# A change to a kernel

A Trainium2 kernel in raw Bass. Each change is traced through the code before it is run; then its result is given, and at the end why.

## The inputs

From the reference program:

~~~python
D_MODEL = 1024
BATCH = 1
SEQ = 1024
DEPTH = 1
DEC_BATCH = 1
DEC_SEQ = 32
PAST_LEN = 1024
CHUNK = 64
Q_BLOCK = 128
EPS = 1e-6
GLA_HEADS = 4
GLA_DK = 64
GLA_DV = 128
GLA_LOWRANK = 16
GLA_GATE_NORM = 16.0
FOX_HEADS = 8
FOX_HD = 64
FOX_SCALE = FOX_HD ** -0.5
MIX_WIDTH = GLA_HEADS * GLA_DV + FOX_HEADS * FOX_HD
IN_SIZES = (GLA_HEADS * GLA_DK, GLA_HEADS * GLA_DK, GLA_HEADS * GLA_DV, GLA_HEADS * GLA_DV,
            GLA_LOWRANK, FOX_HEADS * FOX_HD, FOX_HEADS * FOX_HD, FOX_HEADS * FOX_HD, FOX_HEADS)
IN_WIDTH = sum(IN_SIZES)
PEER_HEADS = 8
PEER_NKEYS = 128
PEER_NEXP = PEER_NKEYS * PEER_NKEYS
PEER_DKEY = 256
PEER_TOPK = 16
PEER_BLOCK = 512
kernel_name = 'hybrid_gla_fox_peer_stream_step'
_drawn_inputs = setup_inputs
def setup_inputs(seed: int = 0) -> dict:
    key = jax.random.key(seed)
    ks = jax.random.split(key, 20)
    f32 = jnp.float32
    def nrm(k, shape, scale):
        return scale * jax.random.normal(k, shape, f32)
    return dict(
        x_prompt=nrm(ks[0], (BATCH, SEQ, D_MODEL), 1.0),
        x_sample=nrm(ks[1], (DEC_BATCH, DEC_SEQ, D_MODEL), 1.0),
        cache_fox_k=nrm(ks[2], (DEPTH, DEC_BATCH, PAST_LEN, FOX_HEADS, FOX_HD), 1.0),
        cache_fox_v=nrm(ks[3], (DEPTH, DEC_BATCH, PAST_LEN, FOX_HEADS, FOX_HD), 1.0),
        cache_fox_logf=jax.nn.log_sigmoid(1.0 + jax.random.normal(ks[4], (DEPTH, DEC_BATCH, PAST_LEN, FOX_HEADS), f32)),
        state_gla=nrm(ks[5], (DEPTH, DEC_BATCH, GLA_HEADS, GLA_DK, GLA_DV), 0.5),
        g_norm1=1.0 + nrm(ks[6], (DEPTH, D_MODEL), 0.02),
        w_in=nrm(ks[7], (DEPTH, D_MODEL, IN_WIDTH), D_MODEL ** -0.5),
        w_gla_a2=nrm(ks[8], (DEPTH, GLA_LOWRANK, GLA_HEADS * GLA_DK), GLA_LOWRANK ** -0.5),
        b_gla_a=nrm(ks[9], (DEPTH, GLA_HEADS * GLA_DK), 0.1),
        g_gla_onorm=1.0 + nrm(ks[10], (DEPTH, GLA_DV), 0.02),
        g_fox_qnorm=1.0 + nrm(ks[11], (DEPTH, FOX_HD), 0.02),
        g_fox_knorm=1.0 + nrm(ks[12], (DEPTH, FOX_HD), 0.02),
        b_fox_f=1.0 + nrm(ks[13], (DEPTH, FOX_HEADS), 0.1),
        w_out=nrm(ks[14], (DEPTH, MIX_WIDTH, D_MODEL), MIX_WIDTH ** -0.5),
        g_norm2=1.0 + nrm(ks[15], (DEPTH, D_MODEL), 0.02),
        w_peer_q=nrm(ks[16], (DEPTH, D_MODEL, PEER_HEADS * PEER_DKEY), D_MODEL ** -0.5),
        peer_subkeys=nrm(ks[17], (DEPTH, PEER_HEADS, 2, PEER_NKEYS, PEER_DKEY // 2), (PEER_DKEY // 2) ** -0.5),
        peer_u=nrm(ks[18], (DEPTH, PEER_NEXP, D_MODEL), D_MODEL ** -0.5),
        peer_v=nrm(ks[19], (DEPTH, PEER_NEXP, D_MODEL), PEER_HEADS ** -0.5),
    )
def setup_inputs(seed=0):
    import zlib
    import numpy as np
    out = dict(_drawn_inputs(seed))
    spreads = {}
    factors = {'g_gla_onorm': 2.863, 'g_fox_qnorm': 4.296, 'g_fox_knorm': 3.125, 'g_norm2': 3.511}
    for name, (base, spread) in spreads.items():
        noise = np.random.default_rng([zlib.crc32(name.encode()), seed]).standard_normal(out[name].shape)
        drawn = base * np.exp(spread * noise) if base else spread * noise
        out[name] = __import__('jax').numpy.asarray(drawn.astype(out[name].dtype))
    for name, factor in factors.items():
        out[name] = (out[name] * factor).astype(out[name].dtype)
    return out
~~~

## The kernel

This version passes the check below. Parts that the changes do not touch are left out, as marked.

~~~python
from contextlib import ExitStack
import concourse.bass as bass
from concourse import mybir
F32 = mybir.dt.float32
BF16 = mybir.dt.bfloat16
U32 = mybir.dt.uint32
ALU = mybir.AluOpType
ACT = mybir.ActivationFunctionType
AX = mybir.AxisListType
P = 128
D = 1024
KD = D // P
T = 1024
TILES = T // P
ALL = TILES + 1
S_T = 32
COPIES = P // S_T
# ... lines 18 to 21 left out
FH, FD = 8, 64
# ... lines 23 to 32 left out
PH, NKEY, DKEY, TOPK = 8, 128, 128, 16
SLOTS = PH * TOPK
LEVELS = [64, 32, 16, 8, 4, 2, 1]
# ... lines 36 to 40 left out
def mix_phase(nc, ctx, io, dram, shared):
    def sb(n, s, d=F32):
        return ctx.enter_context(nc.sbuf_tensor(n, s, d))
# ... lines 44 to 47 left out
    ident = sb("ident", [P, P])
# ... lines 49 to 93 left out
    S = sb("gla_state", [GK, GH, GV])
# ... lines 95 to 109 left out
    O = ps("ps_o", [P, GH, GV])
# ... lines 111 to 116 left out
    def sem(n):
        return ctx.enter_context(nc.semaphore(n))
# ... lines 119 to 123 left out
    x_in = [sem(f"x_loaded{b}") for b in range(2)]
# ... lines 125 to 177 left out
    passed = sem("mix_waits_passed")
# ... lines 179 to 183 left out
    def last(sample):
        return S_T if sample else P
    def over_tiles(eng, tile, prompt_done=None):
# ... lines 187 to 196 left out
    def _(sp):
        for dst, src in ((g1[:], dram["g1"]), (ident[:], dram["ident"]),
                         (tri[:], dram["tri"]), (masks[:], dram["masks"]), (wa[:], io["w_gla_a2"][0]),
                         (ba[:], io["b_gla_a"]), (bf[:], io["b_fox_f"].to_broadcast([P, FH])),
                         (gon[:], io["g_gla_onorm"].to_broadcast([P, GV])),
                         (gqk[:, 0, :], io["g_fox_qnorm"].to_broadcast([P, FD])),
                         (gqk[:, 1, :], io["g_fox_knorm"].to_broadcast([P, FD])),
# ... lines 204 to 210 left out
    def _(pool):
        def load(t, b):
            pool.dma_start(xT[b][:].rearrange("p k t -> p (k t)"), dram["xT"][bass.ds(t, 1)].rearrange("o p n -> (o p) n")).then_inc(x_in[b], 16)
            pool.dma_start(xr[b][:], dram["xr"][bass.ds(t, 1)].rearrange("o p n -> (o p) n")).then_inc(x_in[b], 16)
        def stores(t, b, u, sample):
            out = "s" if sample else "p"
            rows = last(sample)
# ... lines 218 to 258 left out
    def _(act):
# ... lines 260 to 310 left out
    def _(pe):
# ... lines 312 to 394 left out
    def _(dve):
        def tile(t, b, u, sample):
# ... lines 397 to 418 left out
            for l in lv:
                half = LEVELS[l]
# ... lines 421 to 438 left out
            for n, l in enumerate(lv):
                half = LEVELS[l]
# ... lines 441 to 460 left out
            rows = fqk[b][:].rearrange("p c (h d) -> p (c h) d", d=FD)
            dve.tensor_tensor(rows, rows, frs[:].unsqueeze(2).to_broadcast([P, 2 * FH, FD]), ALU.mult).then_inc(f_n, 1)
            wait(dve, f_n, t + 1)
            for c in range(2):
                rows = fqk[b][:, c, :].rearrange("p (h d) -> p h d", d=FD)
                dve.tensor_tensor(rows, rows, gqk[:, c, :].unsqueeze(1).to_broadcast([P, FH, FD]), ALU.mult).then_inc(f_g, 1)
            wait(dve, ds_mm, t + 1)
            for h in range(GH):
                dve.scalar_tensor_tensor(out=S[:, h, :], in0=S[:, h, :], scalar=eb[:, h, n_last - 1:n_last], in1=ds_ps[:, h, :],
                                         op0=ALU.mult, op1=ALU.add).then_inc(s_up, 1)
            wait(dve, o_std, t + 1)
            dve.reciprocal(ors[:], ostd[:]).then_inc(o_rs, 1)
            wait(dve, o_rs, t + 1)
            wait(dve, sg, t + 1)
            for h in range(GH):
                dve.scalar_tensor_tensor(out=mixg[b][:, h * GV:(h + 1) * GV], in0=O[:, h, :], scalar=ors[:, h:h + 1],
                                         in1=zg[b][:, h * GV:(h + 1) * GV], op0=ALU.mult, op1=ALU.mult).then_inc(mixd, 1)
        def past():
# ... lines 479 to 483 left out
            dve.tensor_scalar(past_nc[:], C[0:PB * FH, 0:P], past_carry[:], -1.0, ALU.add, ALU.mult).then_inc(past_r, 1)
            dve.wait_ge(c_c, TILES + 1)
            dve.tensor_scalar(carry[:], C[0:FH, 256:257], -1.0, None, ALU.mult).then_inc(past_r, 1)
# ... lines 487 to 497 left out
        for k in range(KD):
            dve.wait_ge(w_ld[k], 16)
            dve.tensor_scalar(w[:, k, :], w[:, k, :], g1[:, k:k + 1], None, ALU.mult).then_inc(w_sc, 1)
        over_tiles(dve, tile, past)
def attend_phase(nc, ctx, io, dram):
    def sb(n, s, d=F32):
        return ctx.enter_context(nc.sbuf_tensor(n, s, d))
    def ps(n, s, d=F32):
        return ctx.enter_context(nc.psum_tensor(n, s, d))
    def sem(n):
        return ctx.enter_context(nc.semaphore(n))
    KA = FD + 1
    w = sb("w_out", [P, KD, D])
    ident = sb("ident_f", [P, P])
# ... lines 512 to 522 left out
    xm = [sb(f"x_mid{b}", [P, D]) for b in range(2)]
# ... lines 524 to 529 left out
    S = [ps("ps_scores0", [P, 1536]), ps("ps_scores1", [P, 1024])]
    Q = [ps(f"ps_quad{b}", [P, 4, P]) for b in range(2)]
    O = ps("ps_fox_o", [P, FH, FD])
# ... lines 533 to 540 left out
    s_mm = sem("scores_done")
    mx = sem("row_max_ready")
    nmx = sem("neg_max_ready")
    ex = sem("probs_ready")
    p_t = sem("prob_quads_transposed")
    p_ev = sem("prob_quads_ready")
# ... lines 547 to 554 left out
    passed = sem("attend_waits_passed")
    CR = 2
# ... lines 557 to 567 left out
    def _(sp):
        sp.dma_start(ident[:], dram["ident"]).then_inc(cst, 16)
# ... lines 570 to 572 left out
        sp.dma_start(v[:, 0:TILES, :], io["p_fox_v"].rearrange("(n p) c -> p n c", p=P)).then_inc(kv_in, 16)
        for t in range(ALL):
            sample = t == TILES
            rows = S_T if sample else P
# ... lines 577 to 581 left out
            if sample:
                sp.wait_ge(pv, quads_before(TILES) + CR)
# ... lines 584 to 587 left out
                sp.dma_start(kT[FD:KA, :, PAST:PAST + S_T], dram["negc"][:, T:T + S_T].rearrange("(o h) t -> o h t", o=1)).then_inc(kv_in, 16)
                sp.dma_start(v[:, 0:PB, :], io["cache_fox_v"].rearrange("(n p) c -> p n c", p=P)).then_inc(kv_in, 16)
                sp.dma_start(v[0:S_T, PB, :], io["s_fox_v"]).then_inc(kv_in, 16)
            k_src = io["s_fox_k"] if sample else io["p_fox_k"][t * P:(t + 1) * P, :]
            sp.dma_start(kr[0:rows, :], k_src).then_inc(t_in, 16)
# ... lines 593 to 597 left out
            if t:
                sp.dma_start(dram["xm"][t - 1], xm[(t - 1) % 2][:]).then_inc(xm_st, 16)
        sp.wait_ge(xm_r, 2 * ALL)
        sp.dma_start(dram["xm"][ALL - 1], xm[(ALL - 1) % 2][:]).then_inc(xm_st, 16)
        sp.wait_ge(xm_st, 16 * ALL)
    @block.gpsimd
    def _(pool):
        pool.sem_inc(q_cp, CR)
        pool.wait_ge(one, 1)
        for t in range(ALL):
            pool.wait_ge(kq_ev, 4 * (t + 1))
            with pool.Fori(0, FH // 2) as hp:
                for b in range(2):
                    g = FH * t + 2 * hp + b
                    pool.wait_ge(s_mm, g - 1 + CR)
                    pool.sem_inc(passed, 1)
                    pool.tensor_copy(qh[b][:], qT[:, bass.ds(2 * hp + b, 1), :].rearrange("k o t -> k (o t)")).then_inc(q_cp, 1)
    @block.scalar
    def _(act):
        act.sem_inc(ex, CR)
        for t in range(ALL):
            rows = S_T if t == TILES else P
            at = PAST if t == TILES else t * P
            for n in range(4):
                act.wait_ge(kq_t, 4 * t + n + 1)
                hs = slice(4 * (n % 2), 4 * (n % 2) + 4)
                if n < 2:
                    act.activation(kT[0:FD, hs, at:at + rows], Q[n % 2][0:FD, :, 0:rows], ACT.Copy).then_inc(kq_ev, 1)
                else:
                    act.wait_ge(q_cp, FH * t + CR)
                    act.activation(qT[0:FD, hs, :], Q[n % 2][0:FD], ACT.Copy, scale=FOX_SCALE).then_inc(kq_ev, 1)
            total = shape(t)[1]
            wait(act, o_n, t)
            with act.Fori(0, FH // 2) as hp:
                for b in range(2):
                    g = FH * t + 2 * hp + b
                    act.wait_ge(nmx, g + 1)
                    act.wait_ge(p_t, quads_before(t) + (2 * hp + b - 1) * quads(t) + CR)
                    act.sem_inc(passed, 1)
                    src = S[0 if t == TILES else b]
                    act.activation(pr[b][:, 0:total], src[:, 0:total], ACT.Exp, bias=nm[b][:],
                                   accum_out=l[:, bass.ds(2 * hp + b, 1)]).then_inc(ex, 1)
            for n in range(2):
                act.wait_ge(mx_t, 2 * t + n + 1)
                wait(act, y_mm, 2 * t)
                act.activation(mixT[:, 4 * n:4 * n + 4, :], Q[n][:], ACT.Copy).then_inc(mx_ev, 1)
    @block.tensor
    def _(pe):
        pe.sem_inc(s_mm, CR)
# ... lines 647 to 649 left out
        for t in range(ALL):
            sample = t == TILES
            rows = S_T if sample else P
# ... lines 653 to 656 left out
            pe.wait_ge(p_ev, q0 + CR)
            wait(pe, mx_ev, 2 * t)
            for n in range(4):
                if n >= 2:
                    pe.wait_ge(kq_ev, 4 * t + n - 1)
                src, r = (kr, rows) if n < 2 else (qr, P)
                for h in range(4):
                    c = (4 * (n % 2) + h) * FD
                    tr = pe.transpose(Q[n % 2][0:FD, h, 0:r], src[0:r, c:c + FD], ident[0:r, 0:r])
# ... lines 666 to 670 left out
            def scores(h, g, b):
                pe.wait_ge(q_cp, g + 1 + CR)
                dst = S[0 if sample else b]
                pe.wait_ge(ex, g - (0 if sample else 1) + CR)
                pe.sem_inc(passed, 1)
                for lo, hi in chunks:
                    own = hi == total
                    mm = pe.matmul(dst[:, lo:hi], qh[b][:], kT[:, bass.ds(h, 1), lo:hi].rearrange("k o t -> k (o t)"), start=True, stop=not own)
                wd = blocks[-1]
                mm = pe.matmul(dst[:, total - wd:total], identb[:], causal[:, 1 if sample else 0, 0:wd], start=False, stop=True)
                mm.then_inc(s_mm, 1)
            def values(h, g, b, qh0):
                pe.wait_ge(ex, g + 1 + CR)
                pe.sem_inc(passed, 1)
                def turn(q):
                    e = (b * nq + q) % 2
                    pe.wait_ge(p_ev, q0 + qh0 + q - 1 + CR)
                    pe.sem_inc(passed, 1)
                    for n in range(4 * q, min(4 * q + 4, len(blocks))):
                        tr = pe.transpose(Q[e][0:blocks[n], n - 4 * q, :], pr[b][:, n * P:n * P + blocks[n]], ident[:])
                    tr.then_inc(p_t, 1)
                def use(q):
                    e = (b * nq + q) % 2
                    pe.wait_ge(p_ev, q0 + qh0 + q + 1 + CR)
                    pe.sem_inc(passed, 1)
                    for n in range(4 * q, min(4 * q + 4, len(blocks))):
                        mm = pe.matmul(O[:, bass.ds(h, 1), :].rearrange("p o d -> p (o d)"), pT[e][0:blocks[n], n - 4 * q, :],
                                       v[0:blocks[n], n, bass.ts(h, FD)], start=(n == 0), stop=(n == len(blocks) - 1))
                    mm.then_inc(pv, 1)
# ... lines 700 to 705 left out
            with pe.Fori(0, FH // 2) as hp:
# ... lines 707 to 711 left out
            pe.wait_ge(p_ev, quads_before(t + 1) + CR)
            for n in range(2):
                for k in range(4):
                    tr = pe.transpose(Q[n][:, k, :], mix[:, (4 * n + k) * P:(4 * n + k + 1) * P], ident[:])
# ... lines 716 to 718 left out
            pe.wait_ge(ex, FH * (t + 1) + CR)
            for n in range(2):
                for k in range(KD):
                    mm = pe.matmul(S[1][:, n * 512:(n + 1) * 512], mixT[:, k, :], w[:, k, n * 512:(n + 1) * 512], start=(k == 0), stop=(k == KD - 1))
                mm.then_inc(y_mm, 1)
    @block.vector
    def _(dve):
        dve.memset(qT[FD:KA, :, :], 1.0).then_inc(one, 1)
        dve.sem_inc(p_ev, CR)
        for t in range(ALL):
# ... lines 729 to 731 left out
            with dve.Fori(0, FH // 2) as hp:
                for b in range(2):
                    g = FH * t + 2 * hp + b
                    dve.wait_ge(s_mm, g + 1 + CR)
                    dve.tensor_reduce(m[b][:], S[0 if t == TILES else b][:, 0:total], AX.X, ALU.max).then_inc(mx, 1)
                    dve.wait_ge(mx, g + 1)
                    dve.wait_ge(ex, g - 1 + CR)
                    dve.tensor_scalar(nm[b][:], m[b][:], -1.0, None, ALU.mult).then_inc(nmx, 1)
                    for q in range(nq):
# ... lines 741 to 745 left out
                        if full:
                            dve.tensor_copy(pT[e][:, 0:len(full), :], Q[e][:, 0:len(full), :]).then_inc(p_ev, 1)
                        else:
                            dve.tensor_copy(pT[e][0:S_T, 0, :], Q[e][0:S_T, 0, :]).then_inc(p_ev, 1)
            dve.wait_ge(ex, FH * (t + 1) + CR)
            dve.reciprocal(rl[:], l[:]).then_inc(rls, 1)
# ... lines 752 to 754 left out
            dve.tensor_tensor(mix[:, GH * GV:].rearrange("p (h d) -> p h d", d=FD), O[:],
                              rl[:].unsqueeze(2).to_broadcast([P, FH, FD]), ALU.mult).then_inc(o_n, 1)
            for n in range(2):
                dve.wait_ge(y_mm, 2 * t + n + 1 if n else 2 * t + 2)
                wait(dve, xm_st, 16 * (t - 1))
                dve.tensor_tensor(xm[t % 2][:, n * 512:(n + 1) * 512], S[1][:, n * 512:(n + 1) * 512], xr[:, n * 512:(n + 1) * 512], ALU.add).then_inc(xm_r, 1)
def peer_phase(nc, ctx, io, dram):
    def sb(n, s, d=F32):
        return ctx.enter_context(nc.sbuf_tensor(n, s, d))
    def ps(n, s, d=F32):
        return ctx.enter_context(nc.psum_tensor(n, s, d))
    def sem(n):
        return ctx.enter_context(nc.semaphore(n))
    RING = 8
    STEP = 2 * RING
    GRP = 4
    K2 = TOPK * TOPK
    w = sb("w_peer_q", [P, KD, PH * 2 * DKEY])
    sub = sb("subkeys_T", [P, PH * 2, NKEY])
    g2 = sb("g_norm2_rows", [P, D])
    ident = sb("ident_p", [P, P])
    fold = sb("fold_copies", [P, P])
    iota = sb("iota16", [P, TOPK])
    eps = sb("eps_peer", [P, 1])
    xm = [sb(f"x_mid_in{b}", [P, D]) for b in range(2)]
    h2 = [sb(f"h2_rows{b}", [P, D]) for b in range(2)]
    h2T = sb("h2_T", [P, KD, P])
    hss = sb("h2_sumsq", [P, 1])
    hstd = sb("h2_std", [P, 1])
    hrs = sb("h2_rstd", [P, 1])
    qr = sb("peer_q_rows", [P, 2 * DKEY])
    qT = sb("peer_q_T", [P, 2, P])
    s1 = sb("key_scores", [P, 2, NKEY])
    s2 = sb("key_scores_rest", [P, 2, NKEY])
    kv = sb("key_top", [P, 2, TOPK])
    ki = sb("key_top_index", [P, 2, TOPK], U32)
    kf = sb("key_top_index_f", [P, 2, TOPK])
    cand = sb("candidates", [P, TOPK, TOPK])
    cand2 = sb("candidates_rest", [P, TOPK, TOPK])
# ... lines 794 to 800 stand in the diff
    pe_ = sb("top_exp", [P, TOPK])
    psum_ = sb("top_exp_sum", [P, 1])
    pinv = sb("top_exp_sum_inv", [P, 1])
    idx = [sb(f"expert_index{b}", [P, SLOTS], U32) for b in range(2)]
    gw = [sb(f"expert_weight{b}", [P, SLOTS]) for b in range(2)]
    idx_s = sb("sample_index", [P, SLOTS // COPIES], U32)
    gw_s = sb("sample_weight", [P, SLOTS // COPIES])
    ixs = sb("staged_index", [P, 2, RING], U32)
    ring = sb("uv_ring", [P, RING, 2 * D])
    dots = sb("u_dot_h", [P, 2, GRP])
# ... lines 811 to 816 stand in the diff
    QR = ps("ps_q_rows", [P, 512])
    SC = ps("ps_key_scores", [P, 512])
    cst = sem("peer_consts_loaded")
    wld = sem("peer_weights_loaded")
    init = sem("peer_inited")
    x_in = [sem(f"x_mid_loaded{b}") for b in range(2)]
    p_sq = sem("h2_squared")
    p_std = sem("h2_std_ready")
    p_rs = sem("h2_rstd_ready")
    p_h2 = sem("h2_ready")
    p_t = sem("h2_transposed")
    p_ev = sem("h2_T_ready")
    q_mm = sem("peer_q_done")
    q_ev = sem("peer_q_rows_ready")
    qt_t = sem("peer_q_transposed")
    qt_ev = sem("peer_q_T_ready")
    s_mm = sem("key_scores_done")
    s_ev = sem("key_scores_ready")
    chain = sem("routing_steps")
    ex = sem("top_exp_ready")
    nmr = sem("neg_top_ready")
    routed = sem("head_routed")
    spread = sem("sample_slots_spread")
    staged = sem("index_staged")
    slot = [sem(f"uv_landed{r}") for r in range(RING)]
    dotted = sem("u_dotted")
    geld = sem("gelu_ready")
    cfd = sem("coefficients_ready")
    dgd = sem("diagonal_ready")
    summed = sem("v_summed")
# ... lines 847 to 872 stand in the diff
                         (g2[:], io["g_norm2"].to_broadcast([P, D])), (sub[:], dram["subkeys_T"])):
            sp.dma_start(dst, src).then_inc(cst, 16)
# ... lines 875 to 923 stand in the diff
                act.activation(qr[:], QR[:, 0:2 * DKEY], ACT.Copy).then_inc(q_ev, 1)
            if part == 1:
                act.wait_ge(qt_t, n + 1 + CR)
                act.wait_ge(s_mm, n + CR)
                act.activation(qT[:], TB[0][:, 0:2, :], ACT.Copy).then_inc(qt_ev, 1)
            if part == 2:
                act.wait_ge(s_mm, n + 1 + CR)
                act.wait_ge(routed, n + CR)
                act.activation(s1[:], SC[:, 0:2 * NKEY].rearrange("p (c k) -> p c k", c=2), ACT.Copy).then_inc(s_ev, 1)
# ... lines 933 to 981 stand in the diff
            pe.sem_inc(passed, 1)
            for n in range(2):
# ... lines 984 to 993 stand in the diff
                mm.then_inc(q_mm, 1)
            if part == 1:
                pe.wait_ge(q_ev, n + 1 + CR)
                pe.wait_ge(qt_ev, n + CR)
                pe.sem_inc(passed, 1)
                for c in range(2):
                    tr = pe.transpose(TB[0][:, c, :], qr[:, c * DKEY:(c + 1) * DKEY], ident[:])
                tr.then_inc(qt_t, 1)
            if part == 2:
                pe.wait_ge(qt_ev, n + 1 + CR)
                pe.wait_ge(s_ev, n + CR)
                pe.sem_inc(passed, 1)
                for c in range(2):
# ... lines 1007 to 1047 stand in the diff
                dve.sem_inc(passed, 1)
            def did(ins):
                done[0] += 1
                ins.then_inc(chain, 1)
            def top16(values, rest, v, i, count):
                for c in range(count):
                    did(dve.max(out=v(c)[:, 0:8], in_=values(c)))
                ready()
                for c in range(count):
                    did(dve.max_index(out=i(c)[:, 0:8], in_max=v(c)[:, 0:8], in_values=values(c)))
                    did(dve.match_replace(out=rest(c), in_to_replace=v(c)[:, 0:8], in_values=values(c), imm_value=NEG_FILL))
                ready()
                for c in range(count):
                    did(dve.max(out=v(c)[:, 8:16], in_=rest(c)))
# ... lines 1062 to 1136 stand in the diff
    with ExitStack() as ctx:
        attend_phase(nc, ctx, io, dram)
    with ExitStack() as ctx:
        peer_phase(nc, ctx, io, dram)
_WEIGHTS = ["g_norm1", "w_in", "w_gla_a2", "b_gla_a", "g_gla_onorm", "g_fox_qnorm", "g_fox_knorm", "b_fox_f",
            "w_out", "g_norm2", "w_peer_q"]
def kernel(**inputs):
    import numpy as np
    import concourse.bacc as bacc
    from concourse.bass_utils import run_bass_kernel_spmd
    nc = bacc.Bacc("TRN2", target_bir_lowering=False, num_devices=1)
    arrays = {}
    def inp(name, a):
        a = np.ascontiguousarray(a)
        arrays["in_" + name] = a
        return nc.dram_tensor("in_" + name, a.shape, mybir.dt.from_np(a.dtype), kind="ExternalInput").ap()
    def out(name, shape):
        return nc.dram_tensor("out_" + name, shape, F32, kind="ExternalOutput").ap()
    x = {k: np.asarray(v) for k, v in inputs.items()}
    io = {name: inp(name, x[name]) for name in _WEIGHTS}
    io["cache_fox_logf"] = inp("cache_fox_logf", x["cache_fox_logf"])
    io["state_gla"] = inp("state_gla", x["state_gla"][0, 0])
    for s, n in (("p", T), ("s", S_T)):
        io[s + "_fox_k"] = out(s + "_fox_k", (n, FH * FD))
        io[s + "_fox_v"] = out(s + "_fox_v", (n, FH * FD))
        io[s + "_fox_logf"] = out(s + "_fox_logf", (n, FH))
        io[s + "_state"] = out(s + "_state", (GH, GK, GV))
        io["y_" + s] = out("y_" + s, (n, D))
    rows = np.concatenate([x["x_prompt"][0]] + [x["x_sample"][0]] * COPIES).reshape(ALL, P, D)
    dram = {
        "xr": inp("x_rows", rows),
        "xT": inp("x_T", rows.reshape(ALL, P, KD, P).transpose(0, 3, 2, 1).reshape(ALL, P, D)),
    }
    dram["uv"] = inp("peer_uv", np.concatenate([x["peer_u"][0], x["peer_v"][0]], axis=1))
    dram["subkeys_T"] = inp("subkeys_T", x["peer_subkeys"][0].transpose(3, 0, 1, 2).reshape(P, PH * 2, NKEY))
    dram["iota"] = inp("iota16", np.tile(np.arange(TOPK, dtype=np.float32), (P, 1)))
    dram["fold"] = inp("fold_copies", (np.arange(P)[:, None] % S_T == np.arange(P)[None, :] % S_T).astype(np.float32))
    dram["g1"] = inp("g_norm1_T", x["g_norm1"].reshape(KD, P).T)
    s, t = np.arange(P)[:, None], np.arange(P)[None, :]
    tri = np.stack([s <= t, (s <= t) & (s // S_T == t // S_T)], axis=1)
    level = [(s // (2 * h) == t // (2 * h)) & (s % (2 * h) < h) & (t % (2 * h) >= h) for h in LEVELS] + [s == t]
    n, m = np.arange(PB * FH)[:, None], np.arange(PB * FH)[None, :]
    before = (n % FH == m % FH) & (n // FH < m // FH)
    dram["ident"] = inp("ident", np.eye(P, dtype=np.float32))
    dram["tri"] = inp("tri", tri.astype(np.float32))
    dram["masks"] = inp("level_masks", np.stack(level, axis=1).astype(np.uint32))
    dram["earlier"] = inp("earlier_blocks", np.concatenate([before, n % FH == np.arange(FH)[None, :]], axis=1).astype(np.float32))
    import ml_dtypes
    dram["ident_b"] = inp("ident_bf16", np.eye(P, dtype=ml_dtypes.bfloat16))
    dram["causal"] = inp("causal_neg", (np.stack([t > s, t > s % S_T], axis=1) * NEG).astype(ml_dtypes.bfloat16))
    dram["kT_past"] = inp("past_k_T", x["cache_fox_k"][0, 0].transpose(2, 1, 0))
    io["cache_fox_v"] = inp("cache_fox_v", x["cache_fox_v"].reshape(PAST, FH * FD))
    for name, shape in (("xm", (ALL, P, D)), ("q", (ALL, P, FH * FD)), ("mixg", (ALL, P, GH * GV)), ("negc", (FH, ALL * P)), ("negc_past", (PB * FH, P))):
        dram[name] = nc.dram_tensor("scratch_" + name, shape, F32).ap()
# ... lines 1191 to 1194 left out
    return (got("y_p", 1, T, D), got("y_s", 1, S_T, D),
            got("p_fox_k", 1, 1, T, FH, FD), got("p_fox_v", 1, 1, T, FH, FD), got("p_fox_logf", 1, 1, T, FH),
            got("p_state", 1, 1, GH, GK, GV),
            got("s_fox_k", 1, 1, S_T, FH, FD), got("s_fox_v", 1, 1, S_T, FH, FD), got("s_fox_logf", 1, 1, S_T, FH),
            got("s_state", 1, 1, GH, GK, GV))
~~~

## The check

Each version is built for the chip and then run in the instruction-level simulator with its race detector on. The run must end, and the outputs must be finite and agree with the reference within bounds. A version can fail by a data race, a semaphore race, a deadlock, NaN or inf, wrong values, a read of memory that it has not written, or a refusal by the build. The simulator fills memory that was never written with NaN and refuses most reads of bytes that still belong to an earlier tile.

## Change 1, to the kernel above

~~~diff
--- before.py
+++ after.py
@@ -794,7 +794,6 @@
     tv = sb("expert_top", [P, TOPK])
     ti = sb("expert_top_index", [P, TOPK], U32)
     ab = sb("expert_pair", [P, 2, TOPK], U32)
-    abf = sb("expert_pair_f", [P, 2, TOPK])
     hot = sb("expert_pair_one_hot", [P, 2, TOPK, TOPK])
     pick = sb("expert_pair_keys", [P, 2, TOPK])
     nmx = sb("neg_top", [P, 1])
@@ -811,6 +810,7 @@
     gel = sb("gelu_u_dot_h", [P, 2, GRP])
     coef = sb("coefficients", [P, 2, GRP])
     diag = sb("coef_diag", [P, RING, P])
+    sums = [sb(f"v_sums{b}", [P, D]) for b in range(2)]
     res = sb("y_rows", [P, D])
     acc = [ps(f"ps_acc{b}", [P, 2, 512]) for b in range(2)]
     TB = [ps(f"ps_turn{b}", [P, 4, P]) for b in range(2)]
@@ -847,26 +847,50 @@
     a_in = sem("acc_started")
     a_ev = sem("y_rows_ready")
     y_st = sem("y_landed")
+    added = sem("v_added")
+    cleared = sem("sums_cleared")
+    r_free = sem("y_rows_free")
+    spread_w = sem("sample_weights_spread")
     passed = sem("peer_waits_passed")
     CR = 2
     block = ctx.enter_context(nc.Block())
-    def pipeline(eng, pre, step, last, finish):
-        pre(0, 0, 1)
-        with eng.Fori(0, PH) as j:
-            step(None, 0, 0, 0, j)
+    def pipeline(eng, pre, open_, step, finish):
+        pre(0, 0)
+        step(None, 0, 0, (0, 0, 0))
         with eng.Fori(0, TILES // 2) as i:
             for b in range(2):
                 t = 2 * i + b
-                pre(t + 1, 1 - b, i + 1 + b)
-                with eng.Fori(0, PH) as j:
-                    step(t, b, t + 1, 1 - b, j)
+                open_(t, b, i + 1 + b)
+                with eng.Fori(0, PH - 1) as j:
+                    step(t, b, j, (t, b, j + 1))
+                pre(t + 1, 1 - b)
+                step(t, b, PH - 1, (t + 1, 1 - b, 0))
                 finish(t, b)
-        last()
-        with eng.Fori(0, PH // COPIES) as j:
-            step(TILES, 0, None, 0, j)
+        open_(TILES, 0, None)
+        for j in range(PH):
+            step(TILES, 0, j, (TILES, 0, j + 1) if j + 1 < PH else None)
         finish(TILES, 0)
     def nothing(*_):
         pass
+    PT = RING - 2
+    DONE = PT * (SLOTS // RING) * TILES
+    ADDED = 2 * (SLOTS // RING) * TILES
+    def place(r):
+        return r - r // GRP
+    def summed_of(t, j, c, r):
+        return PT * ((SLOTS // RING) * t + 2 * j + c) + place(r) + 1
+    def added_of(t, j, c, r):
+        return 2 * ((SLOTS // RING) * t + 2 * j + c - 1) + r // GRP + 1 + CR
+    def free_of_sample(eng, j, n):
+        r = GRP * (j % 2) + n
+        if j >= 2:
+            eng.wait_ge(summed, DONE + PT + GRP * (j - 2) + n + 1)
+        elif n < GRP - 1:
+            eng.wait_ge(summed, DONE + place(r) + 1)
+        else:
+            eng.wait_ge(added, ADDED - 2 + r // GRP + 1 + CR)
+    def group(t, j, q=0):
+        return (SLOTS // GRP) * t + (j if t is TILES else (STEP // GRP) * j + q)
     @block.sync
     def _(sp):
         for dst, src in ((ident[:], dram["ident"]), (fold[:], dram["fold"]), (iota[:], dram["iota"]),
@@ -875,49 +899,65 @@
         sp.dma_start(w[:], io["w_peer_q"][0].rearrange("(k p) n -> p k n", p=P)).then_inc(wld, 16)
     @block.gpsimd
     def _(pool):
-        def step(t, b, rt, rb, j):
+        def gather(r, index):
+            pool.indirect_dma_start(out=ring[:, r, :], out_offset=None, in_=dram["uv"],
+                                    in_offset=bass.IndirectOffsetOnAxis(ap=index, axis=0)).then_inc(slot[r], 16)
+        def load(t, b):
+            pool.dma_start(xm[b][:], dram["xm"][bass.ds(t, 1)].rearrange("o p n -> (o p) n")).then_inc(x_in[b], 16)
+        def open_(t, b, u):
+            if t is TILES:
+                return
+            pool.wait_ge(a_in, t + CR)
+            pool.wait_ge(p_h2, t + 1)
+            pool.sem_inc(passed, 1)
+            load(t + 1, 1 - b)
+        def step(t, b, j, route):
             if t is None:
                 return
-            base = SLOTS * t + STEP * j
-            src = idx_s if rt is None else idx[b]
+            if t is TILES:
+                pool.wait_ge(spread, COPIES * (j + 1))
+                for n in range(GRP):
+                    free_of_sample(pool, j, n)
+                    gather(GRP * (j % 2) + n, idx_s[:, GRP * j + n:GRP * j + n + 1])
+                return
             for c in range(2):
-                pool.wait_ge(summed, base + RING * c + 1)
-                if rt is None:
-                    pool.wait_ge(spread, 2 * COPIES)
-                else:
-                    pool.wait_ge(routed, PH * (t + 1) + CR)
+                pool.wait_ge(summed, summed_of(t, j, c, 0))
+                pool.wait_ge(added, added_of(t, j, c, 0) - 1)
+                pool.wait_ge(routed, PH * t + j + 1 + CR)
                 pool.sem_inc(passed, 1)
-                pool.tensor_copy(ixs[:, c, :], src[:, bass.ds(STEP * j + RING * c, RING)]).then_inc(staged, 1)
+                pool.tensor_copy(ixs[:, c, :], idx[b][:, bass.ds(STEP * j + RING * c, RING)]).then_inc(staged, 1)
                 pool.wait_ge(staged, 2 * PH * t + 2 * j + c + 1)
                 for r in range(RING):
-                    pool.wait_ge(summed, base + RING * c + r + 1)
+                    if r % GRP < GRP - 1:
+                        pool.wait_ge(summed, summed_of(t, j, c, r))
+                    else:
+                        pool.wait_ge(added, added_of(t, j, c, r))
                     pool.sem_inc(passed, 1)
-                    pool.indirect_dma_start(out=ring[:, r, :], out_offset=None, in_=dram["uv"],
-                                            in_offset=bass.IndirectOffsetOnAxis(ap=ixs[:, c, r:r + 1], axis=0)).then_inc(slot[r], 16)
+                    gather(r, ixs[:, c, r:r + 1])
+        load(0, 0)
         pool.wait_ge(init, 2)
-        pipeline(pool, nothing, step, nothing, nothing)
+        pipeline(pool, nothing, open_, step, nothing)
     @block.scalar
     def _(act):
-        act.sem_inc(q_ev, CR)
-        act.sem_inc(qt_ev, CR)
-        act.sem_inc(s_ev, CR)
-        act.sem_inc(p_ev, CR)
-        act.sem_inc(geld, CR)
+        for given, n in ((q_ev, CR), (qt_ev, CR), (s_ev, CR), (p_ev, CR), (geld, CR), (dgd, PT), (r_free, 1)):
+            act.sem_inc(given, n)
         act.wait_ge(cst, 80)
         act.wait_ge(init, 2)
-        def pre(t, b, u):
-            act.wait_ge(a_in, t - 1 + CR)
-            act.dma_start(xm[b][:], dram["xm"][bass.ds(t, 1)].rearrange("o p n -> (o p) n")).then_inc(x_in[b], 16)
-            act.wait_ge(dotted, SLOTS * (t - 1) + SLOTS + 1)
+        def squares(t, b, u):
             act.wait_ge(x_in[b], 16 * u)
+            act.wait_ge(dotted, SLOTS * (t - 1) + 1 if not isinstance(t, int) or t else 1)
             act.activation(h2[b][:], xm[b][:], ACT.Square, accum_out=hss[:]).then_inc(p_sq, 1)
             act.wait_ge(p_sq, t + 1)
             act.activation(hstd[:], hss[:], ACT.Sqrt, bias=eps[:], scale=1.0 / D).then_inc(p_std, 1)
+        def open_(t, b, u):
+            if t is not TILES:
+                squares(t + 1, 1 - b, u)
+        def pre(t, b):
             act.wait_ge(q_mm, PH * t + CR)
             for n in range(2):
                 act.wait_ge(p_t, 2 * t + n + 1)
                 act.activation(h2T[:, 4 * n:4 * n + 4, :], TB[n][:], ACT.Copy).then_inc(p_ev, 1)
-        def route(n, part):
+        def route_part(n, part):
             if part == 0:
                 act.wait_ge(q_mm, n + 1 + CR)
                 act.wait_ge(qt_t, n + CR)
@@ -933,49 +973,59 @@
             if part == 3:
                 act.wait_ge(nmr, n + 1)
                 act.activation(pe_[:], tv[:], ACT.Exp, bias=nmx[:], accum_out=psum_[:]).then_inc(ex, 1)
-        def step(t, b, rt, rb, j):
-            for q in range(STEP // GRP):
-                if rt is not None:
-                    if q < 3:
-                        route(PH * rt + j, q)
-                if t is not None:
-                    slots(t, j, q, fold if rt is None else ident)
-            if rt is not None:
-                route(PH * rt + j, 3)
-        def slots(t, j, q, matrix):
-            base = SLOTS * t + STEP * j + GRP * q
-            g = (SLOTS // GRP) * t + (STEP // GRP) * j + q
-            act.wait_ge(dotted, base + GRP + 1 + SLOTS)
+        def slots(t, j, q):
+            g = group(t, j, q)
+            act.wait_ge(dotted, GRP * (g + 1) + 1)
             act.wait_ge(cfd, g - 1 + CR)
             act.activation(gel[:, q % 2, :], dots[:, q % 2, :], ACT.Gelu).then_inc(geld, 1)
             act.wait_ge(cfd, g + 1 + CR)
-            for n in range(GRP):
+            for n in range(GRP if t is TILES else GRP - 1):
                 r = (GRP * q + n) % RING
-                act.wait_ge(summed, base + n + 1)
+                if t is TILES:
+                    if n == GRP - 1 and j < 2:
+                        pass
+                    else:
+                        free_of_sample(act, j, n)
+                else:
+                    act.wait_ge(summed, summed_of(t, j, q // 2, r))
+                matrix = fold if t is TILES else ident
                 act.activation(diag[:, r, :], matrix[:], ACT.Copy, scale=coef[:, q % 2, n:n + 1]).then_inc(dgd, 1)
+        def step(t, b, j, route):
+            n = None if route is None else PH * route[0] + route[2]
+            if t is None or t is TILES:
+                if n is not None:
+                    for part in range(3):
+                        route_part(n, part)
+                if t is TILES:
+                    slots(t, j, j % 2)
+                if n is not None:
+                    route_part(n, 3)
+                return
+            route_part(n, 0)
+            slots(t, j, 0)
+            route_part(n, 1)
+            route_part(n, 2)
+            slots(t, j, 1)
+            slots(t, j, 2)
+            route_part(n, 3)
+            slots(t, j, 3)
         def finish(t, b):
-            act.wait_ge(summed, SLOTS * t + (SLOTS if t is not TILES else SLOTS // COPIES) + RING)
-            for n in range(2):
-                act.activation(res[:, n * 512:(n + 1) * 512], acc[b][:, n, :], ACT.Copy).then_inc(a_ev, 1)
             act.wait_ge(a_ev, 2 * t + 2 + 2 * CR)
             if t is TILES:
                 act.dma_start(io["y_s"], res[0:S_T, :]).then_inc(y_st, 16)
             else:
                 act.dma_start(io["y_p"][bass.ts(t, P), :], res[:]).then_inc(y_st, 16)
             act.wait_ge(y_st, 16 * (t + 1))
-        act.sem_inc(a_ev, 2 * CR)
-        act.sem_inc(dgd, RING)
-        pipeline(act, pre, step, nothing, finish)
+            act.sem_inc(r_free, 1)
+        squares(0, 0, 1)
+        pipeline(act, pre, open_, step, finish)
     @block.tensor
     def _(pe):
-        pe.sem_inc(summed, RING)
-        pe.sem_inc(q_mm, CR)
-        pe.sem_inc(qt_t, CR)
-        pe.sem_inc(s_mm, CR)
-        pe.sem_inc(a_in, CR)
+        for given, n in ((summed, PT), (q_mm, CR), (qt_t, CR), (s_mm, CR), (a_in, CR)):
+            pe.sem_inc(given, n)
         pe.wait_ge(cst, 80)
         pe.wait_ge(wld, 16)
-        def pre(t, b, u):
+        def pre(t, b):
             pe.wait_ge(p_h2, t + 1)
             pe.wait_ge(qt_ev, PH * t + CR)
             pe.wait_ge(p_ev, 2 * t + CR)
@@ -984,10 +1034,14 @@
                 for k in range(4):
                     tr = pe.transpose(TB[n][:, k, :], h2[b][:, (4 * n + k) * P:(4 * n + k + 1) * P], ident[:])
                 tr.then_inc(p_t, 1)
-            pe.wait_ge(p_ev, 2 * t + 2 + CR)
-        def route(n, j, part):
+        def route_part(route, part):
+            if route is None:
+                return
+            t, _, j = route
+            n = PH * t + j
             if part == 0:
                 pe.wait_ge(q_ev, n + CR)
+                pe.wait_ge(p_ev, 2 * t + 2 + CR)
                 pe.sem_inc(passed, 1)
                 for k in range(KD):
                     mm = pe.matmul(QR[:, 0:2 * DKEY], h2T[:, k, :], w[:, k, bass.ts(j, 2 * DKEY)], start=(k == 0), stop=(k == KD - 1))
@@ -1007,41 +1061,57 @@
                     mm = pe.matmul(SC[:, c * NKEY:(c + 1) * NKEY], qT[:, c, :], sub[:, bass.ds(2 * j + c, 1), :].rearrange("p o k -> p (o k)"),
                                    start=True, stop=True)
                 mm.then_inc(s_mm, 1)
-        def start(t, b):
+        def open_(t, b, u):
             pe.wait_ge(a_ev, 2 * (t - 1) + 2 * CR)
             for n in range(2):
                 mm = pe.matmul(acc[b][:, n, :], ident[:], xm[b][:, n * 512:(n + 1) * 512], start=True, stop=False, skip_group_check=True)
             mm.then_inc(a_in, 1)
-        def step(t, b, rt, rb, j):
+        def add(b, r):
+            for c in range(2):
+                mm = pe.matmul(acc[b][:, c, :], diag[:, r, :], ring[:, r, D + c * 512:D + (c + 1) * 512], start=False, stop=False, skip_group_check=True)
+            mm.then_inc(summed, 1)
+        def step(t, b, j, route):
+            if t is None or t is TILES:
+                for part in range(3):
+                    route_part(route, part)
+                if t is TILES:
+                    for n in range(GRP):
+                        pe.wait_ge(dgd, DONE + PT + GRP * j + n + 1)
+                        add(b, GRP * (j % 2) + n)
+                return
+            route_part(route, 0)
             for q in range(STEP // GRP):
-                if rt is not None and q < 3:
-                    route(PH * rt + j, j, q)
-                if t is not None:
-                    for n in range(GRP):
-                        r = (GRP * q + n) % RING
-                        pe.wait_ge(dgd, SLOTS * t + STEP * j + GRP * q + n + 1 + RING)
-                        for c in range(2):
-                            mm = pe.matmul(acc[b][:, c, :], diag[:, r, :], ring[:, r, D + c * 512:D + (c + 1) * 512], start=False, stop=False, skip_group_check=True)
-                        mm.then_inc(summed, 1)
-        def pre_and_start(t, b, u):
-            pre(t, b, u)
-            start(t, b)
-        pipeline(pe, pre_and_start, step, nothing, nothing)
+                for n in range(GRP - 1):
+                    r = (GRP * q + n) % RING
+                    pe.wait_ge(dgd, summed_of(t, j, q // 2, r) + PT)
+                    add(b, r)
+                    if q == 0 and n == 1:
+                        route_part(route, 1)
+                if q == 0:
+                    route_part(route, 2)
+        pipeline(pe, pre, open_, step, nothing)
     @block.vector
     def _(dve):
         dve.memset(eps[:], EPS).then_inc(init, 1)
         dve.memset(cand2[:], 0.0).then_inc(init, 1)
-        dve.sem_inc(dotted, SLOTS + 1)
-        dve.sem_inc(cfd, CR)
-        dve.sem_inc(routed, CR)
+        for given, n in ((dotted, 1), (cfd, CR), (routed, CR), (added, CR), (a_ev, 2 * CR)):
+            dve.sem_inc(given, n)
         dve.wait_ge(cst, 80)
-        STEPS = 31
-        def pre(t, b, u):
+        STEPS = 25
+        def rows(t, b):
             dve.wait_ge(p_std, t + 1)
             dve.reciprocal(hrs[:], hstd[:]).then_inc(p_rs, 1)
             dve.wait_ge(p_rs, t + 1)
             dve.scalar_tensor_tensor(out=h2[b][:], in0=xm[b][:], scalar=hrs[:], in1=g2[:], op0=ALU.mult, op1=ALU.mult).then_inc(p_h2, 1)
-        def route(n, rb, j):
+        def open_(t, b, u):
+            if t is TILES:
+                return
+            dve.wait_ge(a_ev, 2 * (t - 1) + 2 * CR)
+            dve.memset(sums[b][:], 0.0).then_inc(cleared, 1)
+            dve.wait_ge(cleared, t + 1)
+            rows(t + 1, 1 - b)
+        def router(t, rb, j):
+            n = PH * t + j
             done = [0]
             def ready():
                 dve.wait_ge(chain, STEPS * n + done[0])
@@ -1062,75 +1132,105 @@
                 ready()
                 for c in range(count):
                     did(dve.max_index(out=i(c)[:, 8:16], in_max=v(c)[:, 8:16], in_values=rest(c)))
+            def keys():
+                dve.wait_ge(s_ev, n + 1 + CR)
+                dve.sem_inc(passed, 1)
+                top16(lambda c: s1[:, c, :], lambda c: s2[:, c, :], lambda c: kv[:, c, :], lambda c: ki[:, c, :], 2)
+            def sums_of_keys():
                 ready()
-            dve.wait_ge(s_ev, n + 1 + CR)
-            dve.sem_inc(passed, 1)
-            top16(lambda c: s1[:, c, :], lambda c: s2[:, c, :], lambda c: kv[:, c, :], lambda c: ki[:, c, :], 2)
-            did(dve.tensor_tensor(cand[:], kv[:, 0, :].unsqueeze(2).to_broadcast([P, TOPK, TOPK]),
-                                  kv[:, 1, :].unsqueeze(1).to_broadcast([P, TOPK, TOPK]), ALU.add))
-            did(dve.tensor_copy(kf[:], ki[:]))
-            ready()
-            flat = cand[:].rearrange("p a b -> p (a b)")
-            flat2 = cand2[:].rearrange("p a b -> p (a b)")
-            top16(lambda c: flat, lambda c: flat2, lambda c: tv[:], lambda c: ti[:], 1)
-            did(dve.tensor_scalar(nmx[:], tv[:, 0:1], -1.0, None, ALU.mult))
-            did(dve.tensor_scalar(ab[:, 0, :], ti[:], 4, None, ALU.logical_shift_right))
-            did(dve.tensor_scalar(ab[:, 1, :], ti[:], TOPK - 1, None, ALU.bitwise_and))
-            ready()
-            dve.sem_inc(nmr, 1)
-            did(dve.tensor_copy(abf[:], ab[:]))
-            ready()
-            did(dve.tensor_tensor(hot[:], abf[:].unsqueeze(3).to_broadcast([P, 2, TOPK, TOPK]),
-                                  iota[:].unsqueeze(1).unsqueeze(1).to_broadcast([P, 2, TOPK, TOPK]), ALU.is_equal))
-            ready()
-            did(dve.tensor_tensor(hot[:], hot[:], kf[:].unsqueeze(2).to_broadcast([P, 2, TOPK, TOPK]), ALU.mult))
-            ready()
-            did(dve.tensor_reduce(pick[:], hot[:], AX.X, ALU.add))
-            ready()
-            did(dve.scalar_tensor_tensor(out=idx[rb][:, bass.ts(j, TOPK)], in0=pick[:, 0, :], scalar=float(NKEY), in1=pick[:, 1, :],
-                                         op0=ALU.mult, op1=ALU.add))
-            dve.wait_ge(ex, n + 1)
-            did(dve.reciprocal(pinv[:], psum_[:]))
-            ready()
-            did(dve.tensor_scalar(gw[rb][:, bass.ts(j, TOPK)], pe_[:], pinv[:], None, ALU.mult))
-            ready()
-            dve.sem_inc(routed, 1)
-            while done[0] < STEPS:
-                dve.sem_inc(chain, 1)
+                did(dve.tensor_tensor(cand[:], kv[:, 0, :].unsqueeze(2).to_broadcast([P, TOPK, TOPK]),
+                                      kv[:, 1, :].unsqueeze(1).to_broadcast([P, TOPK, TOPK]), ALU.add))
+                did(dve.tensor_copy(kf[:], ki[:]))
+                ready()
+                flat = cand[:].rearrange("p a b -> p (a b)")
+                flat2 = cand2[:].rearrange("p a b -> p (a b)")
+                top16(lambda c: flat, lambda c: flat2, lambda c: tv[:], lambda c: ti[:], 1)
+                dve.tensor_scalar(nmx[:], tv[:, 0:1], -1.0, None, ALU.mult).then_inc(nmr, 1)
+            def experts():
+                ready()
+                did(dve.tensor_scalar(ab[:, 0, :], ti[:], 4, None, ALU.logical_shift_right))
+                did(dve.tensor_scalar(ab[:, 1, :], ti[:], TOPK - 1, None, ALU.bitwise_and))
+                ready()
+                did(dve.tensor_tensor(hot[:], ab[:].unsqueeze(3).to_broadcast([P, 2, TOPK, TOPK]),
+                                      iota[:].unsqueeze(1).unsqueeze(1).to_broadcast([P, 2, TOPK, TOPK]), ALU.is_equal))
+                dve.wait_ge(ex, n + 1)
+                dve.reciprocal(pinv[:], psum_[:]).then_inc(chain, 1)
                 done[0] += 1
-            assert done[0] == STEPS
+                ready()
+                did(dve.tensor_tensor(hot[:], hot[:], kf[:].unsqueeze(2).to_broadcast([P, 2, TOPK, TOPK]), ALU.mult))
+                ready()
+                did(dve.tensor_reduce(pick[:], hot[:], AX.X, ALU.add))
+                did(dve.tensor_scalar(gw[rb][:, bass.ts(j, TOPK)], pe_[:], pinv[:], None, ALU.mult))
+                ready()
+                did(dve.scalar_tensor_tensor(out=idx[rb][:, bass.ts(j, TOPK)], in0=pick[:, 0, :], scalar=float(NKEY), in1=pick[:, 1, :],
+                                             op0=ALU.mult, op1=ALU.add))
+                assert done[0] == STEPS, done
+                ready()
+                dve.sem_inc(routed, 1)
+            return keys, sums_of_keys, experts
         def dot(t, b, j, q):
-            base = SLOTS * t + STEP * j + GRP * q
-            g = (SLOTS // GRP) * t + (STEP // GRP) * j + q
-            dve.wait_ge(geld, g - 1 + CR)
+            dve.wait_ge(geld, group(t, j, q) - 1 + CR)
             for n in range(GRP):
                 r = (GRP * q + n) % RING
-                dve.wait_ge(slot[r], 16 * ((SLOTS // RING) * t + 2 * j + (GRP * q) // RING + 1))
+                uses = (SLOTS // RING) * t + (j // 2 if t is TILES else 2 * j + q // 2) + 1
+                dve.wait_ge(slot[r], 16 * uses)
                 dve.tensor_tensor_reduce(out=ring[:, r, 0:D], in0=ring[:, r, 0:D], in1=h2[b][:], scale=1.0, scalar=0.0,
                                          op0=ALU.mult, op1=ALU.add, accum_out=dots[:, q % 2, n:n + 1]).then_inc(dotted, 1)
-        def weigh(t, b, j, q, weights):
-            base = SLOTS * t + STEP * j + GRP * q
-            g = (SLOTS // GRP) * t + (STEP // GRP) * j + q
+        def weigh(t, b, j, q):
+            g = group(t, j, q)
             dve.wait_ge(geld, g + 1 + CR)
-            dve.wait_ge(dgd, base - GRP + RING)
-            dve.tensor_tensor(coef[:, q % 2, :], gel[:, q % 2, :], weights[:, bass.ds(STEP * j + GRP * q, GRP)], ALU.mult).then_inc(cfd, 1)
-        def step(t, b, rt, rb, j):
-            if t is not None:
-                weights = gw_s if rt is None else gw[b]
+            if t is TILES:
+                dve.wait_ge(dgd, DONE + PT + GRP * (j - 1) if j else DONE + PT - 3)
+                dve.tensor_tensor(coef[:, q % 2, :], gel[:, q % 2, :], gw_s[:, GRP * j:GRP * j + GRP], ALU.mult).then_inc(cfd, 1)
+                return
+            dve.wait_ge(dgd, 3 * (g - 1) + PT)
+            dve.wait_ge(added, g - 1 + CR)
+            dve.tensor_tensor(coef[:, q % 2, :], gel[:, q % 2, :], gw[b][:, bass.ds(STEP * j + GRP * q, GRP)], ALU.mult).then_inc(cfd, 1)
+            dve.wait_ge(cfd, g + 1 + CR)
+            dve.wait_ge(added, g + CR)
+            r = (GRP * q + GRP - 1) % RING
+            dve.scalar_tensor_tensor(out=sums[b][:], in0=ring[:, r, D:], scalar=coef[:, q % 2, GRP - 1:GRP], in1=sums[b][:],
+                                     op0=ALU.mult, op1=ALU.add).then_inc(added, 1)
+        def step(t, b, j, route):
+            pieces = router(*route) if route else (nothing,) * 3
+            if t is None:
+                for piece in pieces:
+                    piece()
+            elif t is TILES:
+                for c in range(COPIES):
+                    p = slice(c * S_T, (c + 1) * S_T)
+                    o = TOPK * j + GRP * c
+                    dve.tensor_copy(idx_s[p, GRP * j:GRP * j + GRP], idx[b][p, o:o + GRP]).then_inc(spread, 1)
+                for c in range(COPIES):
+                    p = slice(c * S_T, (c + 1) * S_T)
+                    o = TOPK * j + GRP * c
+                    dve.tensor_copy(gw_s[p, GRP * j:GRP * j + GRP], gw[b][p, o:o + GRP]).then_inc(spread_w, 1)
+                dve.wait_ge(spread_w, COPIES * (j + 1))
+                dot(t, b, j, j % 2)
+                pieces[0]()
+                weigh(t, b, j, j % 2)
+                pieces[1]()
+                pieces[2]()
+            else:
                 for q in range(STEP // GRP):
                     dot(t, b, j, q)
-                    weigh(t, b, j, q, weights)
-            if rt is not None:
-                route(PH * rt + j, rb, j)
-        def last():
-            dve.wait_ge(routed, PH * ALL + CR)
-            n = SLOTS // COPIES
-            for c in range(COPIES):
-                p = slice(c * S_T, (c + 1) * S_T)
-                dve.tensor_copy(idx_s[p, :], idx[0][p, c * n:(c + 1) * n]).then_inc(spread, 1)
-                dve.tensor_copy(gw_s[p, :], gw[0][p, c * n:(c + 1) * n]).then_inc(spread, 1)
-            dve.wait_ge(spread, 2 * COPIES)
-        pipeline(dve, pre, step, last, nothing)
+                    if q >= 1:
+                        pieces[q - 1]()
+                    weigh(t, b, j, q)
+        def finish(t, b):
+            dve.wait_ge(r_free, t + 1)
+            dve.wait_ge(summed, DONE + PT + GRP * PH if t is TILES else PT * (SLOTS // RING) * (t + 1) + PT)
+            if t is not TILES:
+                dve.wait_ge(added, (SLOTS // GRP) * (t + 1) + CR)
+            for n in range(2):
+                half = slice(n * 512, (n + 1) * 512)
+                if t is TILES:
+                    ins = dve.tensor_copy(res[:, half], acc[b][:, n, :])
+                else:
+                    ins = dve.tensor_tensor(res[:, half], acc[b][:, n, :], sums[b][:, half], ALU.add)
+                ins.then_inc(a_ev, 1)
+        rows(0, 0)
+        pipeline(dve, nothing, open_, step, finish)
 def program(nc, io, dram):
     with ExitStack() as ctx:
         mix_phase(nc, ctx, io, dram, None)
~~~

### Trace

1. Hunks in order.
- `abf` goes; `sums` (two [P, 1024] fp32) comes.
- New semaphores `added`, `cleared`, `r_free`, `spread_w`; `pipeline` now routes head j+1 while tile t consumes head j; helpers `summed_of`, `added_of`, `free_of_sample`, `group`.
- Pool takes over the `xm` loads; gathers wait on `summed` or `added`.
- ACT makes three diagonals per group (four for the sample); `finish` only stores `res`.
- PE adds three slots per group; `p_ev` wait moves into part 0.
- DVE: `STEPS` 25, router in three pieces, every fourth slot added into `sums`, sample slots spread per head, `finish` evacuates `acc`.

2. Does it fit? Bytes per partition: `w` 65536, `ring` 65536, `sub` 8192, `xm` 8192, `h2` 8192, `sums` 8192; `g2`, `h2T`, `diag`, `res` 4096 each; the rest about 12.6 KB. The total is near 192,800. The Trainium skill's SBUF page gives about 208 KiB usable, so there is room. PSUM: `acc` 4 banks, `TB` 2, `QR` 1, `SC` 1, eight as before.

3. Prompt ring accounting. `PT` = 6; `place` sends r = 0,1,2,4,5,6 to 0..5. `summed` starts at 6. For round R = 16t+2j+c, `summed_of` = 6R+place+1, which is the seed plus all of round R-1 up to this slot.
- R=0, r=0: 1 against 6, passes.
- R=1, r=4: 10 = 6+3+1, the first round's fourth add.
- R=127, r=6: 768.

`added` starts at 2, and `added_of` = 2(R-1)+r//4+3. R=0, r=3: 1. R=1, r=7: 4, meaning two adds. Both free exactly the previous user. PE waits `summed_of + PT` on `dgd`, seeded with 6, so it sees its own diagonal.

4. Could a gather overwrite bytes still in use by the dot, since slot 3 now waits only on `added`? The add follows `cfd`, which follows `geld`, which follows `dotted`; so the dot has completed. Slots 0–2 reach the dot through `dgd` and `summed`. `ixs[:, c, :]`: `added_of(t, j, c, 0) - 1` = 2R means every round through R-2 is consumed, the last user of that half. The ring is sound.

5. Coefficients. Group g writes `coef[:, q % 2]`, last used by g-2. `dgd >= 3*(g-1)+PT` covers ACT's reads and `added >= g-1+CR` covers the DVE read. Before the add, `cfd >= g+1+CR` closes the same-engine read-after-write that the VectorE page warns of, and `added >= g+CR` orders successive additions into `sums`. g=0 asks for 3, 1, 3, 2 against seeds 6, 2, 2 plus its own increment, 2. `memset(sums[b])` is followed by `cleared >= t+1`, so the first addition sees zeros.

6. Router count. `keys`: 2+4+2+2 = 10. `sums_of_keys`: 2+1+2+1+1 = 7. `experts`: 2, 1, reciprocal 1, 1, 1, 1, 1 = 8. The total is 25, as asserted. The removed trailing `ready()` in `top16`: `sums_of_keys` and `experts` each open with one. `nmx` reads `tv[:, 0:1]`, which an earlier `ready()` covers. ACT's Exp also reads `tv[:, 8:16]`; the `ready()` before the last `max_index` precedes issue of `nmx`, whose completion raises `nmr`. `tv` and `nmx` are rewritten only after `ex >= n+1`. `pinv`, `pick` and `gw` have a `ready()` before each reader. `routed` rises after count 25.

7. Is `hot` legal with `ab` U32 against `iota` fp32? The VectorE page says compute is fp32 with integer operands converted; values 0..15 are exact. The Trainium skill does not state a rule against two stream dtypes in one instruction. This leaves a small build risk.

8. Deadlock in one prompt step.
- ACT: part 0, slots 0, parts 1 and 2, slots 1, slots 2, part 3, slots 3.
- PE: part 0, two adds, part 1, third add, part 2, then groups 1–3.
- DVE: dot 0, weigh 0, dot 1, keys, weigh 1, dot 2, sums, weigh 2, dot 3, experts, weigh 3.

Slots 0 needs only dot 0 and weigh 0. Keys needs part 2, behind slots 0 and PE's first adds. Slots 1 needs weigh 1, after keys. Part 3 needs `nmr`, raised before weigh 2. Experts needs `ex` from part 3, behind slots 2, which weigh 2 feeds. Pool needs `routed` for head j, finished one step earlier. No cycle appears.

9. Tile turnover. `open_(t)` loads xm[1-b] after `a_in >= t+CR`, that is after PE starts 0..t-1, and `p_h2 >= t+1`. `x_in` counts: t=0 waits 16 on x_in[1]; t=1 waits 32 on x_in[0]; t=2 waits 32 on x_in[1], all matching. `squares(t+1)` waits `dotted >= 128t+1`: every dot of tile t-1, last user of h2[1-b]. `pre(t+1)` runs before the last step; its waits on `q_mm` 8(t+1)+2 and `qt_ev` the same are met by head 7, routed at j = 6, and that on `p_ev` 2(t+1)+2 by `pre(t)`. `TB[0]` goes back to query turns only after `p_ev >= 2t+2+CR` in part 0.

10. `finish`. DVE waits `r_free >= t+1` (seed 1), `summed >= 96(t+1)+6`, `added >= 32(t+1)+2`, then one PSUM input plus `sums`, which the PSUM page permits. PE's next start writes the other `acc`, and reuses this one after `a_ev >= 2(t+1)+4`, so no bank is shared. ACT stores after `a_ev >= 2t+6`, waits `y_st`, frees `res`. Evacuation is ordered.

11. Sample. `DONE` = 768, `ADDED` = 256. j=0, n=0: `summed >= 769` = 6·127+6+1, slot 0 of round 127. n=3: `added >= 257`, group 254's addition; j=1: 258. j>=2 waits `DONE+PT+4(j-2)+n+1`. ACT skips the wait for n=3, j<2: was `diag[:, 3]` or `[:, 7]` read before? Prompt never writes or reads them, so nothing is owed. `weigh` j=0: `dgd >= 771` = 6+3·255, group 254's last read; j=1: 774. Group numbers run 256+j; `uses` = 128+j//2+1. Spread columns 4j..4j+3 take 16j+4c from copy c, with `spread` 4(j+1) and `spread_w` closing the readers. ACT runs parts 0–2 of the next head before slots j; DVE takes keys between dot and weigh, which agrees. Values add up through `fold`.

12. Weighing. Every new count traced lands on the right producer, and no cycle or bank overlap was found. The riskiest new access is DVE's read of `ring[:, r, D:]` with slot reuse on `added`, closed by `pool.wait_ge(added, added_of(t, j, c, r))`. The residual doubt is the mixed-dtype compare in step 7. The forecast is a pass.

Verdict before the run: it passes the check (chance of passing: 86 in 100).

### Result

The version passed the check.

## Why change 1 passed

A near version deadlocked:

~~~text
DeadlockException: Deadlock detected!
simulate(): machine quiescent with 14 timeline(s) still parked — deadlock:
  Core 0: DVE waits for ACT, ACT waits for DVE.
  The program has branches, so an instruction said to be still to come may never run.
  Core 0: DVE is stuck at I-8664 (Reciprocal, kernel.py:1157): top_exp_ready (Sem209) is 1 and must be >= 2. ACT I-6798 (Activation, kernel.py:975) would add 1, but comes 8 instructions after I-6784, where ACT is stuck; 10 more instructions would add to it.
[cut]
~~~

From that version to this one:

~~~diff
--- before.py
+++ after.py
@@ -1008,6 +1008,6 @@
             slots(t, j, 1)
             slots(t, j, 2)
+            route_part(n, 3)
             slots(t, j, 3)
-            route_part(n, 3)
         def finish(t, b):
             act.wait_ge(a_ev, 2 * t + 2 + 2 * CR)
@@ -1167,11 +1167,4 @@
                 assert done[0] == STEPS, done
                 ready()
-                if t is TILES:
-                    for c in range(COPIES):
-                        p = slice(c * S_T, (c + 1) * S_T)
-                        o = TOPK * j + GRP * c
-                        dve.tensor_copy(gw_s[p, GRP * j:GRP * j + GRP], gw[rb][p, o:o + GRP]).then_inc(spread_w, 1)
-                        dve.tensor_copy(idx_s[p, GRP * j:GRP * j + GRP], idx[rb][p, o:o + GRP]).then_inc(spread, 1)
-                    dve.wait_ge(spread_w, COPIES * (j + 1))
                 dve.sem_inc(routed, 1)
             return keys, sums_of_keys, experts
@@ -1205,4 +1198,13 @@
                     piece()
             elif t is TILES:
+                for c in range(COPIES):
+                    p = slice(c * S_T, (c + 1) * S_T)
+                    o = TOPK * j + GRP * c
+                    dve.tensor_copy(idx_s[p, GRP * j:GRP * j + GRP], idx[b][p, o:o + GRP]).then_inc(spread, 1)
+                for c in range(COPIES):
+                    p = slice(c * S_T, (c + 1) * S_T)
+                    o = TOPK * j + GRP * c
+                    dve.tensor_copy(gw_s[p, GRP * j:GRP * j + GRP], gw[b][p, o:o + GRP]).then_inc(spread_w, 1)
+                dve.wait_ge(spread_w, COPIES * (j + 1))
                 dot(t, b, j, j % 2)
                 pieces[0]()
~~~

The place that broke in the near version was the ACT order in a prompt step. DVE runs dot 3, `experts`, then weigh 3. `experts` waits `dve.wait_ge(ex, n + 1)`, and only `route_part(n, 3)` raises `ex`. `slots(t, j, 3)` waits `act.wait_ge(cfd, g + 1 + CR)`, and weigh 3 raises that `cfd`. So part 3 must precede slots 3. It does, and it can be reached: `nmr` rises in `sums_of_keys`, before weigh 2, and slots 2 needs nothing from DVE later than weigh 2.

The near version put `route_part(n, 3)` after `slots(t, j, 3)`. The message shows DVE at the Reciprocal with `top_exp_ready` 1 and needing 2, so n = 1: head 1, routed at j = 0 of tile 0. ACT's Activation, which would add 1, comes 8 instructions behind where ACT is stuck. That stop is likely the `cfd` wait of slots 3: it needs 6, while weigh 0 to 2 leave 2 + 3 = 5. Three wait and Activation pairs, the `nmr` wait and the Exp make 8.

The rule comes from the code and the message: each engine issues in order, and two engines each wait for an increment behind the other's wait. The moved spread copies, the other difference, are not needed for this cycle. A chip run is not run.

The trace in hindsight. The forecast was right. Step 8 decided it: it writes out both engines' orders and says "Experts needs ex from part 3, behind slots 2, which weigh 2 feeds", which is the order that the near version broke. Step 12 names the `ring` read as the riskiest access; the near run shows the ACT order to be a place that did break. The pass settles step 7's doubt for the build and the simulator: the compare of U32 `ab` with fp32 `iota` was accepted, and the outputs stayed within bounds; a chip is not run. No step rested on left-out lines.

To carry over. When routing is interleaved with slot work across engines, write each engine's order for one loop trip and check that each wait's producer does not stand behind a wait fed from beyond it, as `ex` and `cfd` do here.
